# A change to a kernel

A Trainium2 kernel in raw Bass. Each change is traced through the code before it is run; then its result is given, and at the end why.

## The inputs

From the reference program:

~~~python
D_MODEL = 2048
BATCH = 1
SEQ = 256
DEPTH = 1
CHUNK = 64
Q_BLOCK = 128
FOX_HEADS = 8
FOX_HEAD_DIM = 128
FOX_WIDTH = FOX_HEADS * FOX_HEAD_DIM
HG_HEADS = 8
HG_KEY_DIM = 128
HG_VAL_DIM = 128
HG_KW = HG_HEADS * HG_KEY_DIM
HG_VW = HG_HEADS * HG_VAL_DIM
PEER_HEADS = 8
PEER_NKEYS = 128
PEER_EXPERTS = PEER_NKEYS * PEER_NKEYS
PEER_DKEY = 256
PEER_HALF = PEER_DKEY // 2
PEER_TOPK = 16
PEER_TOK_BLOCK = 128
EPS = 1e-6
SPLIT_SIZES = (FOX_WIDTH, FOX_WIDTH, FOX_WIDTH, FOX_HEADS,
               HG_KW, HG_KW, HG_VW, HG_VW,
               D_MODEL, D_MODEL)
N_IN = sum(SPLIT_SIZES)
kernel_name = "fox_hgrn2_peer_gated_hybrid"
_drawn_inputs = setup_inputs
def setup_inputs(seed: int = 0) -> dict:
    key = jax.random.key(seed)
    ks = jax.random.split(key, 16)
    f32 = jnp.float32
    nrm = lambda k, shape, s: (jax.random.normal(k, shape, f32) * s)
    return {
        "x": nrm(ks[0], (BATCH, SEQ, D_MODEL), 1.0),
        "norm1_g": 1.0 + nrm(ks[1], (DEPTH, D_MODEL), 0.02),
        "w_in": nrm(ks[2], (DEPTH, D_MODEL, N_IN), D_MODEL ** -0.5),
        "fox_f_bias": 2.0 + nrm(ks[3], (DEPTH, FOX_HEADS), 0.1),
        "hg_lb_logits": nrm(ks[4], (DEPTH + 1, HG_KW), 0.1),
        "hg_norm_g": 1.0 + nrm(ks[5], (DEPTH, HG_VW), 0.02),
        "w_a_up": nrm(ks[6], (DEPTH, FOX_WIDTH, D_MODEL), FOX_WIDTH ** -0.5),
        "w_b_up": nrm(ks[7], (DEPTH, HG_VW, D_MODEL), HG_VW ** -0.5),
        "w_o": nrm(ks[8], (DEPTH, D_MODEL, D_MODEL), D_MODEL ** -0.5),
        "norm2_g": 1.0 + nrm(ks[9], (DEPTH, D_MODEL), 0.02),
        "peer_wq": nrm(ks[10], (DEPTH, D_MODEL, PEER_HEADS * PEER_DKEY), D_MODEL ** -0.5),
        "peer_keys": nrm(ks[11], (DEPTH, PEER_HEADS, 2, PEER_NKEYS, PEER_HALF), PEER_HALF ** -0.5),
        "peer_u": nrm(ks[12], (DEPTH, PEER_EXPERTS, D_MODEL), D_MODEL ** -0.5),
        "peer_v": nrm(ks[13], (DEPTH, PEER_EXPERTS, D_MODEL), (PEER_HEADS * PEER_TOPK) ** -0.5),
        "norm_f_g": 1.0 + nrm(ks[14], (D_MODEL,), 0.02),
    }
def setup_inputs(seed=0):
    import zlib
    import numpy as np
    out = dict(_drawn_inputs(seed))
    spreads = {}
    factors = {'norm1_g': 4.518,
     'fox_f_bias': 3.882,
     'hg_lb_logits': 8.0,
     'hg_norm_g': 21.357,
     'norm2_g': 64.0,
     'norm_f_g': 7.763}
    for name, (base, spread) in spreads.items():
        noise = np.random.default_rng([zlib.crc32(name.encode()), seed]).standard_normal(out[name].shape)
        drawn = base * np.exp(spread * noise) if base else spread * noise
        out[name] = __import__('jax').numpy.asarray(drawn.astype(out[name].dtype))
    for name, factor in factors.items():
        out[name] = (out[name] * factor).astype(out[name].dtype)
    return out
~~~

## The kernel

This version passes the check below. Parts that the changes do not touch are left out, as marked.

~~~python
import numpy as np
import concourse.bass as bass
from concourse import mybir
from contextlib import ExitStack
P = 128
S = 256
NT = S // P
D = 2048
KD = D // P
H = 8
HW = H * P
GW = 512
# ... lines 13 to 15 left out
TOPK = 16
NSEL = H * TOPK
# ... lines 18 to 23 left out
G_HQF, G_HIG, G_FQK, G_FV, G_GA, G_AUP, G_GB, G_WO, G_WQ, G_END = 0, 4, 8, 12, 14, 18, 22, 30, 34, 38
# ... lines 25 to 27 left out
    return (HW if narrow else D) // P // UK
UNIT0 = [sum(units_of(i) for i in range(g)) for g in range(G_END + 1)]
# ... lines 30 to 45 stand in the diff
    uses = [("vectors", 0)] + [(f"h{n}", n % 2) for n in range(4)]
    for lv in range(MASKED):
# ... lines 48 to 50 left out
    for pair in range(4):
# ... lines 52 to 60 left out
def use_number(name):
    half, count = half_of(name), 0
    for other, h in USES:
# ... lines 64 to 69 stand in the diff
class Chain:
    def __init__(self, engine, sem):
        self.engine, self.sem, self.n, self.turn = engine, sem, 0, 0
    def link(self, instruction):
        self.n += 1
        instruction.then_inc(self.sem, 1)
        self.engine.wait_ge(self.sem, self.n + self.turn)
    def enter(self, i, links):
        self.turn, self.start, self.links = i * links, self.n, links
    def leave(self, turns):
        assert self.n - self.start == self.links, (self.n - self.start, self.links)
        self.n, self.turn = self.start + self.links * turns, 0
def build(nc, x, norm1_g, w_in, fox_f_bias, hg_lb_logits, hg_norm_g, w_a_up, w_b_up, w_o, norm2_g,
          peer_wq, peer_keys, peer_u, v_gather, v_dense, norm_f_g, out):
    fp32, u32, f32r = mybir.dt.float32, mybir.dt.uint32, mybir.dt.float32r
    ALU, ACT, AX = mybir.AluOpType, mybir.ActivationFunctionType, mybir.AxisListType
    ds = bass.ds
# ... lines 87 to 94 left out
    u_rows = peer_u.rearrange("l e d -> (l e) d")
    ctx = ExitStack()
    with ctx:
        def sb(name, shape, dt=fp32):
            return ctx.enter_context(nc.sbuf_tensor(name, shape, dt))
        def sem(name):
            return ctx.enter_context(nc.semaphore(name))
# ... lines 102 to 105 left out
        wff = sb("wff", [P, KD, H])
        wff_hi, wff_lo = sb("wff_hi", [P, KD, H], f32r), sb("wff_lo", [P, KD, H], f32r)
        ff_bias = sb("ff_bias", [H, 1])
        c_tok = sb("c_tok", [P, NT, H])
        lb = sb("lb", [P, 4, H])
# ... lines 111 to 119 stand in the diff
        def at(name, kib, shape, dt=fp32):
            return nc.alloc_sbuf_tensor_at(name, [P, *shape], dt, offset=arena_at + int(kib * 1024))
        X = at("X", 0, [NT, D])
        hT_hi = at("hT_hi", 16, [KD, S], f32r)
        hT_lo = at("hT_lo", 32, [KD, S], f32r)
        raw = at("raw", 48, [2, UK, GW])
# ... lines 126 to 132 stand in the diff
        ob_hi = at("ob_hi", 112, [H, S], f32r)
        ob_lo = at("ob_lo", 120, [H, S], f32r)
        Z2 = at("Z2", 128, [16 * S])
        h2T_lo = at("h2T_lo", 128, [KD, S], f32r)
        ya_hi = at("ya_hi", 128, [H, S], f32r)
# ... lines 138 to 140 left out
        T2 = at("T2", 168, [16 * S])
        A2 = at("A2", 184, [3 * HW])
        masks = at("masks", 196, [LEVELS, P])
        weight_of1 = at("weight_of1", 32, [P, P])
        weight_of = [[at(f"weight_of0_{q}", kib, [P // PIECES, P]) for q, kib in enumerate((16, 128, 144, 168))],
# ... lines 146 to 149 left out
        gain_f = at("gain_f", 16, [D])
        starts = [at(f"starts{n}", kib, [CW]) for n, kib in enumerate((123, 125.5, 195, 197.5, 165.5))]
        ff_room = at("ff_room", 200, [2 * KB])
        room = [0]
        def carve(name, *shape, dt=fp32):
# ... lines 155 to 161 stand in the diff
        spot = [0]
        def spare(name, *shape, dt=fp32):
# ... lines 164 to 166 left out
        topv, topf, topi = spare("topv", 16, TOPK), spare("topf", 16, TOPK), spare("topi", 16, TOPK, dt=u32)
        best = spare("best", NT, NSEL)
        expert = at("expert", 200, [NT, NSEL], u32)
        bpos, bposf, rest = spare("bpos", 3, NSEL, dt=u32), spare("bposf", 3, NSEL), spare("rest", 2 * P)
        ij = spare("ij", NT, 2, NSEL)
# ... lines 172 to 182 left out
        level = [T2[:, 0:8 * S], T2[:, 8 * S:16 * S]]
        hg_gain = T2[:, 0:HW]
        prob = T2[:, 2 * HW:2 * HW + 2 * 384].rearrange("p (a s) -> p a s", a=2)
        probT = T2[:, 3 * HW:3 * HW + 2 * 384].rearrange("p (a s) -> p a s", a=2)
        squares = T2[:, 0:4 * GW].rearrange("p (a n) -> p a n", n=GW)
        gain2 = T1[:, 0:D]
        cand, hot = T2[:, 0:2 * S], T2[:, 2 * S:4 * S]
        attn = A2[:, 0:2 * HW].rearrange("p (u s) -> p u s", s=P)
        attn_across = A2[:, 2 * HW:3 * HW].rearrange("p (h s) -> p h s", s=P)
        yaT = A2[:, 0:2 * HW].rearrange("p (h s) -> p h s", h=H)
        keys_sb = A2[:, 0:2 * HW].rearrange("p (u d) -> p u d", d=P)
        ff = T2[0:H, 0:4 * S].rearrange("p (n s) -> p n s", s=S)
        neg_c = ff_room[0:H, 0:S]
        iota_p = ff_room[:, S:S + P]
        acc = ctx.enter_context(nc.psum_tensor("acc", [P, 2, 2 * GW], fp32))
        scr = ctx.enter_context(nc.psum_tensor("scr", [P, 2, 2 * GW], fp32))
# ... lines 199 to 201 left out
        unit_done, group_done = sem("unit_done"), sem("group_done")
        acc_free = [sem("acc_free0"), sem("acc_free1")]
        scr_ready = [sem("scr_ready0"), sem("scr_ready1")]
        scr_free = [sem("scr_free0"), sem("scr_free1")]
        consts_ready, pool_step, dve_step = sem("consts_ready"), sem("pool_step"), sem("dve_step")
        squared, mean_ready, root_ready, normed = sem("squared"), sem("mean_ready"), sem("root_ready"), sem("normed")
        r_ready, h2_ready = sem("r_ready"), sem("h2_ready")
# ... lines 209 to 222 left out
        ga_ready, gb_ready, gb_used = sem("ga_ready"), sem("gb_ready"), sem("gb_used")
        merged_hi, merged_split = sem("merged_hi"), sem("merged_split")
        keys_in, gain2_in, gain_f_in, keys_copied, q_copied = sem("keys_in"), sem("gain2_in"), sem("gain_f_in"), sem("keys_copied"), sem("q_copied")
        h_used = sem("h_used")
        shifted, gate_exp, expert_ready = sem("shifted"), sem("gate_exp"), sem("expert_ready")
# ... lines 228 to 237 stand in the diff
        e_hi_ready, e_ready, v_hi_ready, v_ready, v_used = (
            sem("e_hi_ready"), sem("e_ready"), sem("v_hi_ready"), sem("v_ready"), sem("v_used"))
# ... lines 240 to 242 left out
        def _(sp):
# ... lines 244 to 247 left out
            def load(src, cols, m, u, wait=True):
                if wait:
                    sp.wait_ge(lo_ready, u - 1)
                    sp.sem_inc(granted_w, 1)
                sp.dma_start(raw[:, m % 2, :, :], src[:, m * UK:(m + 1) * UK, cols]).then_inc(raw_landed[m % 2], 16)
# ... lines 253 to 257 left out
            for m in range(4):
                load(w_in_d, slice(COL_HQ, COL_HQ + GW), m, m, wait=m >= 2)
            sp.dma_start(wff[:, :, :], w_in_d[:, :, COL_FF:COL_FF + H]).then_inc(small_in, 16)
# ... lines 261 to 292 left out
        def _(pool):
            g = nc.gpsimd
            steps = Chain(pool, pool_step)
# ... lines 296 to 323 left out
            for lv in range(LEVELS):
# ... lines 325 to 331 left out
                if lv < LEVELS - 2:
                    last = g.tensor_tensor(e_up, b_up, ref, ALU.subtract)
# ... lines 334 to 338 left out
                           ).then_inc(hg_gain_in, 16)
            pool.wait_ge(ya_split, 2)
# ... lines 341 to 376 stand in the diff
                    pool.wait_ge(v_used, 2 * P // PIECES)
                    pool.dma_start(gain_f[:, :], norm_f_g.rearrange("(l f) -> l f", l=1).partition_broadcast(P)
                                   .rearrange("q l f -> q (l f)")).then_inc(gain_f_in, 16)
                if s == CRING - 1:
                    pool.wait_ge(scattered, 2 + NT * P // SC)
                if s >= CRING:
                    pool.wait_ge(x_added, s - CRING + 1)
                pool.sem_inc(granted, 1)
# ... lines 385 to 388 left out
        def _(act):
            a = nc.scalar
            def hi(g, m, i=0, per=0):
# ... lines 392 to 395 left out
                a.activation(w_hi[:, m % 2, :, :], raw[:, m % 2, :, :], ACT.Copy).then_inc(hi_ready, 1)
# ... lines 397 to 400 left out
            a.activation(N1[:, 1, :], X[:, 1, :], ACT.Square, accum_out=stat[:, 0, 1:2]).then_inc(squared, 1)
# ... lines 402 to 404 left out
            def split_hi(name, to, ready):
                half = half_of(name)
                act.wait_ge(scr_ready[half], use_number(name))
                a.activation(to, scr[:, half, :].rearrange("p (k s) -> p k s", k=to.shape[1]),
                             ACT.Copy).then_inc(ready, 1)
# ... lines 410 to 414 left out
            a.activation(lb[:, 0:2, :], lb[:, 2:4, :], ACT.Exp).then_inc(lb_exp, 1)
# ... lines 416 to 463 left out
            def exps(pair):
                for n in range(4 * pair, 4 * pair + 4):
# ... lines 466 to 469 left out
                    a.activation(p, p, ACT.Exp, bias=fstat[:, 0, n:n + 1],
                                 accum_out=fstat[:, 1, n:n + 1]).then_inc(exp_ready, 1)
# ... lines 472 to 503 left out
            for n in range(4):
# ... lines 505 to 511 left out
                act.sem_inc(acc_free[0], 1)
            def hi_merged(n):
                act.wait_ge(gb_used, 2 + n)
# ... lines 515 to 524 left out
            def square_x(n):
                act.wait_ge(normed, 4 + n + 1)
                for t in range(NT):
                    done = 1 + NT * n + t
                    act.wait_ge(squared, done)
                    a.activation(squares[:, done % 4, :], X[:, t, n * GW:(n + 1) * GW], ACT.Square,
                                 accum_out=stat[:, 5, 4 * t + n:4 * t + n + 1]).then_inc(squared, 1)
# ... lines 532 to 546 left out
            for t in range(NT):
                a.activation(N1[:, t, :], N1[:, t, :], ACT.Copy, scale=stat[:, 3, t:t + 1]).then_inc(h2_ready, 1)
            hi(G_WQ + 1, 2)
            hi(G_WQ + 1, 3)
# ... lines 551 to 602 stand in the diff
                    act.wait_ge(v_used, 4 * pair - 4)
                q, at0 = 2 * pair // (P // PIECES), 2 * pair % (P // PIECES)
                for t in range(NT):
                    last = a.activation(e_hi[:, pair % 2, t, :],
                                        weight_of[t][q][:, at0:at0 + 2, :].rearrange("p a s -> p (a s)"), ACT.Copy)
                last.then_inc(e_hi_ready, 1)
            high_e(0)
            for n in range(BLOCKS):
# ... lines 611 to 613 left out
                a.activation(v_hi[:, n % 2, :], v_raw[n % RAWS][:, :], ACT.Copy).then_inc(v_hi_ready, 1)
# ... lines 615 to 617 left out
            for n in range(NT):
                act.wait_ge(y_summed, n + 1)
                a.activation(junk, X[:, n, :], ACT.Square, accum_out=stat[:, 0, n:n + 1]).then_inc(squared, 1)
# ... lines 621 to 624 left out
        def _(dve):
# ... lines 626 to 632 stand in the diff
            def lo(g, m):
# ... lines 634 to 639 left out
            def inverse_root(n, width, count):
                m, root, r, s = (stat[:, k, 0:n] for k in (1, 2, 3, 4))
                v.tensor_scalar(m, stat[:, 0, 0:n], 1.0 / width, EPS, ALU.mult, ALU.add).then_inc(mean_ready, 1)
# ... lines 643 to 648 left out
            def lo_h(n, second=False):
                half = scratch(f"h2{n}" if second else f"h{n}")
                done, to_hi, to_lo = (4 + n + 1, h2T_hi, h2T_lo) if second else (n + 1, hT_hi, hT_lo)
                dve.wait_ge(h_hi_ready, done)
# ... lines 653 to 655 left out
                dve.wait_ge(h_ready, done)
                dve.sem_inc(scr_free[half], 1)
            half = scratch("vectors")
            link(v.tensor_copy(vecT[:, :], scr[:, half, 0:16]))
            dve.sem_inc(scr_free[half], 1)
# ... lines 661 to 686 left out
            def copy_group(g, to):
                dve.wait_ge(group_done, g + 1)
                src = acc[:, g % 2, :]
                if len(to.shape) == 3:
                    src = src.rearrange("p (t n) -> p t n", t=NT)
# ... lines 692 to 903 left out
            def times_ya(n):
                dve.wait_ge(group_done, G_AUP + n + 1)
                dve.wait_ge(ga_ready, n + 1)
                part = T1[:, n * 2 * GW:(n + 1) * 2 * GW]
# ... lines 908 to 941 left out
            def add_yb(n):
# ... lines 943 to 946 left out
                part = T1[:, n * 2 * GW:(n + 1) * 2 * GW]
# ... lines 948 to 976 left out
            def add_residual(n):
                dve.wait_ge(group_done, G_WO + n + 1)
                cols = slice(n * GW, (n + 1) * GW)
                part = X[:, :, cols]
                link(v.tensor_tensor(part, part, acc[:, n % 2, :].rearrange("p (t n) -> p t n", t=NT), ALU.add))
                dve.sem_inc(acc_free[n % 2], 1)
                dve.wait_ge(gain2_in, 16)
                v.tensor_tensor(N1[:, :, cols], part, gain2[:, cols].unsqueeze(1).to_broadcast([P, NT, GW]),
                                ALU.mult).then_inc(normed, 1)
# ... lines 986 to 1003 left out
            dve.sem_inc(r_ready, 1)
            def top16(values, src, indices):
                w = src.shape[1]
                link(v.max(values[:, 0:8], src))
                v.max_index(indices[:, 0:8], values[:, 0:8], src)
                link(v.match_replace(rest[:, 0:w], values[:, 0:8], src, -3.0e38))
# ... lines 1010 to 1042 stand in the diff
                dve.sem_inc(q_copied, 1)
# ... lines 1044 to 1057 stand in the diff
                copy_q(n - 1)
                lo(G_WQ + n, 2)
                copy_scores(n - 1)
                if n < 3:
                    top_keys(0, 2 * n - 2)
                lo(G_WQ + n, 3)
# ... lines 1064 to 1092 stand in the diff
                dve.wait_ge(gate_exp, t + 1)
# ... lines 1094 to 1106 stand in the diff
                dve.wait_ge(ij_landed, t + 1)
                v.tensor_copy(ijT[:, t, :, :], scr[:, 0, 0:2 * P].rearrange("p (c s) -> p c s", c=2)
                              ).then_inc(ij_ready, 1)
                dve.wait_ge(ij_ready, t + 1)
            def copy_gate(t):
                dve.wait_ge(gate_landed, t + 1)
# ... lines 1113 to 1141 stand in the diff
                for t in range(NT):
                    last = v.tensor_tensor(e_lo[:, pair % 2, t, :],
                                           weight_of[t][q][:, at0:at0 + 2, :].rearrange("p a s -> p (a s)"),
                                           e_hi[:, pair % 2, t, :].bitcast(fp32), ALU.subtract)
                last.then_inc(e_ready, 1)
            def add_start(s):
# ... lines 1148 to 1151 left out
                v.scalar_tensor_tensor(out=X[:, t, 0:CW], in0=starts[s % CRING][:, :], scalar=weight[:, t, k:k + 1],
                                       in1=X[:, t, 0:CW], op0=ALU.mult, op1=ALU.add).then_inc(x_added, 1)
# ... lines 1154 to 1164 left out
            dve.wait_ge(x_added, NT * NSEL)
            y = [acc[:, :, :].rearrange("p a n -> p (a n)"), scr[:, :, :].rearrange("p a n -> p (a n)")]
            dve.wait_ge(v_used, 2 * BLOCKS)
            for t in range(NT):
                v.tensor_tensor(X[:, t, CW:D], y[t][:, 0:DW], X[:, t, CW:D], ALU.add).then_inc(y_summed, 1)
# ... lines 1170 to 1172 left out
            for n in range(2 * NT):
                t, cols = n // 2, slice(n % 2 * D // 2, (n % 2 + 1) * D // 2)
                v.scalar_tensor_tensor(out=X[:, t, cols], in0=X[:, t, cols], scalar=stat[:, 3, t:t + 1],
                                       in1=gain_f[:, cols], op0=ALU.mult, op1=ALU.mult).then_inc(y_ready, 1)
        @block.tensor
        def _(pe):
            t_ = nc.tensor
            def enter(name):
                if use_number(name) > 1:
                    pe.wait_ge(scr_free[half_of(name)], use_number(name) - 1)
                return half_of(name)
            def done(name, last):
                last.then_inc(scr_ready[half_of(name)], 1)
            def transposed_unit(g, m, src, i=0, per=0):
# ... lines 1187 to 1191 left out
                for k in range(UK):
                    kk = m * UK + k
                    for f in range(FB):
                        to, cols = acc[:, g % 2, f * S:(f + 1) * S], slice(f * P, (f + 1) * P)
# ... lines 1196 to 1202 left out
            def natural_unit(g, m, src, i=0, per=0):
# ... lines 1204 to 1208 left out
                for k in range(UK):
                    kk = m * UK + k
                    for t in range(NT):
                        to, cols = acc[:, g % 2, t * GW:(t + 1) * GW], slice(t * P, (t + 1) * P)
# ... lines 1213 to 1306 left out
            def logits(pair):
                half = enter(f"qk{pair}")
                for b in range(2):
                    h = 2 * pair + b
                    for t in range(NT):
                        at0, width = b * GW + (0, P)[t], (t + 1) * P
                        to = scr[:, half, at0:at0 + width]
# ... lines 1314 to 1415 left out
            def turn_ij(t):
                if t:
                    pe.wait_ge(ij_ready, t)
                pe.wait_ge(expert_ready, 4 * t + 4)
                for c in range(2):
                    last = t_.transpose(scr[:, 0, c * P:(c + 1) * P], ij[:, t, c, :], ident[:, :])
                last.then_inc(ij_landed, 1)
# ... lines 1423 to 1451 stand in the diff
                e_cols = slice(n % 2 * P, (n % 2 + 1) * P)
                for c in range(2):
                    pe.wait_ge(v_ready, 2 * n + c + 1)
                    for t in range(NT):
                        flat = (acc, scr)[t][:, :, :].rearrange("p a n -> p (a n)")
                        eh, el = e_hi[:, n // 2 % 2, t, e_cols], e_lo[:, n // 2 % 2, t, e_cols]
                        for at0, end in VPIECES[c]:
                            to, cols = flat[:, at0:end], slice(at0, end)
# ... lines 1460 to 1484 left out
~~~

## The check

Each version is built for the chip and then run in the instruction-level simulator with its race detector on. The run must end, and the outputs must be finite and agree with the reference within bounds. A version can fail by a data race, a semaphore race, a deadlock, NaN or inf, wrong values, a read of memory that it has not written, or a refusal by the build. The simulator fills memory that was never written with NaN and refuses most reads of bytes that still belong to an earlier tile.

## Change 1, to the kernel above

~~~diff
--- before.py
+++ after.py
@@ -30,16 +30,21 @@
 LEVELS = 8
 MASKED = LEVELS - 1
 SLOTS = 8
-ROUNDS = H * TOPK // SLOTS
+GATHERS = NT * NSEL
+FOUR = 4
+GROUPS = GATHERS // FOUR
 SC = 4
 CW = 640
 DW = D - CW
 VHALF = (slice(0, 768), slice(768, DW))
 VPIECES = (((0, 512), (512, 768)), ((768, 1024), (1024, DW)))
 BLOCKS = P
+BATCHES = P // SC
 CRING = 5
 RAWS = 3
 PIECES = 4
+SPREAD_FROM, SPREAD_TWICE = 44, 52
+IJ_GROUP = 56
 NEG = -1.0e30
 TANH_A, TANH_B = 0.7978845608028654, 0.044715
 def scratch_uses():
@@ -64,6 +69,12 @@
         count += h == half
         if other == name:
             return count
+def on_pool(q):
+    return q % FOUR == FOUR - 1 and q != GATHERS - 1
+def spread(g):
+    twice = 2 * max(0, g - SPREAD_TWICE)
+    first = max(0, min(g, SPREAD_TWICE) - SPREAD_FROM) + twice
+    return range(first, first + (g >= SPREAD_FROM) + (g >= SPREAD_TWICE))
 def halves(a, size):
     blocks = a.rearrange("p (n u h) -> p n u h", u=2, h=size // 2)
     return blocks[:, :, 0, :], blocks[:, :, 1, :]
@@ -111,9 +122,7 @@
         stat = sb("stat", [P, 6, 16])
         fstat = sb("fstat", [P, 3, 16])
         iota16 = sb("iota16", [P, TOPK])
-        stage = sb("stage", [P, 2, SLOTS], u32)
         gsum = sb("gsum", [P, 2, H])
-        ij_stage = sb("ij_stage", [P, 2, SC])
         KB = 256
         arena_at = (nc.sbuf_base + 31) // 32 * 32
         sb("arena", [P, 202 * KB])
@@ -126,7 +135,7 @@
         w_hi = at("w_hi", 64, [2, UK, GW], f32r)
         w_lo = at("w_lo", 80, [2, UK, GW], f32r)
         slots = at("slots", 32, [SLOTS, D])
-        scores = at("scores", 16, [NT, 16, P])
+        scores = [at("scores0", 16, [16, P]), at("scores1", 160, [16, P])]
         Z1 = at("Z1", 96, [16 * S])
         h2T_hi = at("h2T_hi", 96, [KD, S], f32r)
         N1 = at("N1", 112, [NT, D])
@@ -155,7 +164,7 @@
             lo, room[0] = room[0], room[0] + int(np.prod(shape)) * 4
             assert room[0] <= 16 * 1024
             return nc.alloc_sbuf_tensor_at(name, [P, *shape], dt, offset=arena_at + 96 * 1024 + lo)
-        weight, gate, hid = carve("weight", NT, NSEL), carve("gate", NSEL), carve("hid", 3, NSEL)
+        weight, gate, hid = carve("weight", NT, NSEL), carve("gate", NSEL), carve("hid", 4, NSEL)
         ijT, gateT = carve("ijT", NT, 2, P), carve("gateT", NT, P)
         hot_a, hot_b = carve("hot_a", 2, SC, P), carve("hot_b", 2, SC, P)
         hot_a1 = at("hot_a1", 160, [4, SC, P])
@@ -228,10 +237,11 @@
         granted, granted_w = sem("granted"), sem("granted_w")
         row_landed = [sem(f"row_landed{j}") for j in range(SLOTS)]
         row_used = [sem(f"row_used{j}") for j in range(SLOTS)]
+        h2_rows, product_ready = sem("h2_rows"), sem("product_ready")
         tanh_in, tanh_ready, weight_ready = sem("tanh_in"), sem("tanh_ready"), sem("weight_ready")
         ij_landed, ij_ready, gate_landed, gateT_ready = sem("ij_landed"), sem("ij_ready"), sem("gate_landed"), sem("gateT_ready")
         a_dist, a_ready, b_hot_ready, hot_used, scattered = (
-            sem("a_dist"), [sem("a_ready0"), sem("a_ready1_even"), sem("a_ready1_odd")], sem("b_hot_ready"), sem("hot_used"), sem("scattered"))
+            sem("a_dist"), [sem("a_ready0"), sem("a_ready1_pool"), sem("a_ready1_dve"), sem("a_ready1_act")], sem("b_hot_ready"), sem("hot_used"), sem("scattered"))
         start_landed = [sem(f"start_landed{j}") for j in range(CRING)]
         x_added = sem("x_added")
         v_landed = [sem(f"v_landed{j}") for j in range(RAWS)]
@@ -341,36 +351,35 @@
             pool.dma_start(keys_sb, keys_d).then_inc(keys_in, 16)
             pool.wait_ge(merged_split, 4)
             pool.dma_start(gain2, norm2_g.partition_broadcast(P).rearrange("q l f -> q (l f)")).then_inc(gain2_in, 16)
-            for t in range(NT):
-                for pair in range(4):
-                    pool.wait_ge(expert_ready, 4 * t + pair + 1)
-                    first_round = t * ROUNDS + pair * ROUNDS // 4
-                    with pool.Fori(0, ROUNDS // 8) as i:
-                        steps.enter(i, 2)
-                        for side in range(2):
-                            steps.link(g.tensor_copy(stage[:, side, :], expert[:, t, ds(
-                                pair * NSEL // 4 + (2 * i + side) * SLOTS, SLOTS)]))
-                            for j in range(SLOTS):
-                                if t == 0 and pair == 0 and side == 0 and j == 2:
-                                    pool.wait_ge(group_done, G_END)
-                                pool.wait_ge(row_used[j], 1 + first_round + 2 * i + side)
-                                pool.sem_inc(granted, 1)
-                                pool.indirect_dma_start(
-                                    slots[:, j, :], None, u_rows,
-                                    bass.IndirectOffsetOnAxis(ap=stage[:, side, j:j + 1], axis=0)
-                                ).then_inc(row_landed[j], 16)
-                        steps.leave(ROUNDS // 8)
-            with pool.Fori(0, P // SC // 4) as i:
-                steps.enter(i, 2)
-                for side in range(2):
-                    pool.wait_ge(hot_used, P // SC - 1 + 2 * (2 * i + side))
-                    steps.link(g.tensor_copy(ij_stage[:, side, :], ijT[:, 1, 0, ds((2 * i + side) * 2 * SC, SC)]))
-                    pool.sem_inc(granted, 1)
-                    for c in range(SC):
-                        last = g.tensor_scalar(hot_a1[:, 2 * side, c, :], iota_p, ij_stage[:, side, c:c + 1], None,
-                                               ALU.is_equal)
-                    last.then_inc(a_ready[1], 1)
-                steps.leave(P // SC // 4)
+            def gather(q):
+                t, k, j = q // NSEL, q % NSEL, q % SLOTS
+                if k % (2 * TOPK) == 0:
+                    pool.wait_ge(expert_ready, q // (2 * TOPK) + 1)
+                if q == 2:
+                    pool.wait_ge(group_done, G_END)
+                if q >= SLOTS:
+                    pool.wait_ge(row_used[j], q // SLOTS)
+                pool.sem_inc(granted, 1)
+                pool.indirect_dma_start(slots[:, j, :], None, u_rows,
+                                        bass.IndirectOffsetOnAxis(ap=expert[:, t, k:k + 1], axis=0)
+                                        ).then_inc(row_landed[j], 16)
+            def product(q):
+                j = q % SLOTS
+                pool.wait_ge(row_landed[j], 16 * (q // SLOTS + 1))
+                g.tensor_tensor(slots[:, j, :], slots[:, j, :], N1[:, q // NSEL, :], ALU.mult).then_inc(product_ready, 1)
+            pool.wait_ge(h2_ready, NT)
+            for n in range(GROUPS):
+                for q in range(FOUR * n, FOUR * n + FOUR):
+                    gather(q)
+                if n:
+                    product(FOUR * n - 1)
+            for n in range(0, BATCHES, 2):
+                pool.wait_ge(hot_used, BATCHES + n - 1)
+                pool.sem_inc(granted, 1)
+                for c in range(SC):
+                    last = g.tensor_scalar(hot_a1[:, n % 4, c, :], iota_p, ijT[:, 1, 0, n * SC + c:n * SC + c + 1], None,
+                                           ALU.is_equal)
+                last.then_inc(a_ready[1], 1)
             pool.wait_ge(h_used, 2)
             for s in range(NT * NSEL):
                 if s == NSEL:
@@ -551,52 +560,67 @@
             with act.Fori(0, 2) as i:
                 for m in range(4):
                     hi(G_WQ + 2, m, i, 4)
-            def scatter_out(t, n, done, pieces):
-                act.wait_ge(hot_used, 2 + done + 1)
-                src = acc[:, n % 2, 0:SC * P].rearrange("p (s a) -> p s a", a=P)
+            def rows_to_psum(t):
+                act.wait_ge(h2_ready, NT)
                 if t:
-                    a.activation(weight_of1[:, :, ds(pieces, SC)].rearrange("p a s -> p s a"), src, ACT.Copy
+                    for q in range(NSEL - SLOTS, NSEL):
+                        if not on_pool(q):
+                            act.wait_ge(row_used[q % SLOTS], q // SLOTS + 1)
+                for half in range(2):
+                    if t == 0:
+                        act.wait_ge(acc_free[half], 1 + G_END // 2)
+                    a.activation(acc[:, half, :], N1[:, t, half * 2 * GW:(half + 1) * 2 * GW], ACT.Copy
+                                 ).then_inc(h2_rows, 1)
+            def sum_product(q):
+                act.wait_ge(product_ready, q // FOUR + 1)
+                row = slots[:, q % SLOTS, :]
+                a.activation(row, row, ACT.Copy, accum_out=hid[:, q // NSEL, q % NSEL:q % NSEL + 1]
+                             ).then_inc(row_used[q % SLOTS], 1)
+            def weight_curves(t):
+                act.wait_ge(shifted, t + 1)
+                a.activation(gate[:, :], gate[:, :], ACT.Exp).then_inc(gate_exp, 1)
+                act.wait_ge(tanh_in, t + 1)
+                a.activation(hid[:, 2, :], hid[:, 2, :], ACT.Tanh).then_inc(tanh_ready, 1)
+            def scatter_out(t, n):
+                act.wait_ge(hot_used, 2 + t * BATCHES + n + 1)
+                src = scr[:, n % 2, SC * P:2 * SC * P].rearrange("p (s a) -> p s a", a=P)
+                tokens = slice(n * SC, (n + 1) * SC)
+                if t:
+                    a.activation(weight_of1[:, :, tokens].rearrange("p a s -> p s a"), src, ACT.Copy
                                  ).then_inc(scattered, 1)
                     return
                 for q in range(PIECES):
                     w = P // PIECES
-                    to = weight_of[t][q][:, :, ds(pieces, SC)].rearrange("p a s -> p s a")
+                    to = weight_of[t][q][:, :, tokens].rearrange("p a s -> p s a")
                     last = a.activation(to, src[:, :, q * w:(q + 1) * w], ACT.Copy)
                 last.then_inc(scattered, 1)
-            def hot_first(t, side, n, made):
-                act.wait_ge(hot_used, P // SC - 1 + n if t else 1 + n)
-                to = (hot_a, hot_a1)[t]
+            def hot_first(t, n):
+                act.wait_ge(hot_used, BATCHES + n - 1 if t else 1 + n)
+                to = hot_a1[:, n % 4, :, :] if t else hot_a[:, n % 2, :, :]
                 for c in range(SC):
-                    last = a.activation(to[:, side, c, :], iota_p, ACT.Abs, scale=-1.0,
-                                        bias=ijT[:, t, 0, ds(n * SC + c, 1)])
+                    last = a.activation(to[:, c, :], iota_p, ACT.Abs, scale=-1.0,
+                                        bias=ijT[:, t, 0, n * SC + c:n * SC + c + 1])
                 last.then_inc(a_dist, 1)
-                act.wait_ge(a_dist, 1 + made)
-                a.activation(to[:, side, :, :], to[:, side, :, :], ACT.Relu, scale=-1.0,
-                             bias=1.0).then_inc(a_ready[2 * t], 1)
-            for t in range(NT):
-                act.wait_ge(shifted, t + 1)
-                a.activation(gate[:, :], gate[:, :], ACT.Exp).then_inc(gate_exp, 1)
-                act.wait_ge(tanh_in, t + 1)
-                a.activation(hid[:, 1, :], hid[:, 1, :], ACT.Tanh).then_inc(tanh_ready, 1)
-                if t == 0:
+                act.wait_ge(a_dist, BATCHES + n // 4 + 1 if t else n + 1)
+                a.activation(to, to, ACT.Relu, scale=-1.0, bias=1.0).then_inc(a_ready[3 if t else 0], 1)
+            rows_to_psum(0)
+            for i in range(GROUPS):
+                if i == GROUPS // 2 - 1:
+                    rows_to_psum(1)
+                if i < GROUPS - 1:
+                    sum_product(FOUR * i + FOUR - 1)
+                if i == GROUPS // 2 + 1:
+                    weight_curves(0)
                     act.wait_ge(ij_ready, 1)
-                    with act.Fori(0, P // SC // 4) as i:
-                        for k in range(4):
-                            n = 4 * i + k
-                            hot_first(0, k % 2, n, n)
-                            scatter_out(0, k, n, n * SC)
-            hot_first(1, 1, 1, P // SC)
-            def four_batches(i, last=False):
-                for k in range(4):
-                    n = 4 * i + k
-                    if k == 0:
-                        hot_first(1, 3, n + 3, P // SC + 1 + 2 * i)
-                    if k == 2 and not last:
-                        hot_first(1, 1, n + 3, P // SC + 2 + 2 * i)
-                    scatter_out(1, k % 2, P // SC + n, n * SC)
-            with act.Fori(0, P // SC // 4 - 1) as i:
-                four_batches(i)
-            four_batches(P // SC // 4 - 1, True)
+                for n in spread(i):
+                    hot_first(0, n)
+                    scatter_out(0, n)
+            weight_curves(1)
+            act.wait_ge(ij_ready, 2)
+            for n in range(BATCHES):
+                if n % 4 == 0:
+                    hot_first(1, n + 3)
+                scatter_out(1, n)
             act.wait_ge(scattered, 2 + NT * P // SC)
             def high_e(pair):
                 if pair >= 2:
@@ -626,7 +650,7 @@
             v = nc.vector
             steps = Chain(dve, dve_step)
             link = steps.link
-            for free in (*acc_free, *row_used, gb_used):
+            for free in (*acc_free, gb_used):
                 dve.sem_inc(free, 1)
             for free in (hot_used, scattered):
                 dve.sem_inc(free, 2)
@@ -1010,33 +1034,43 @@
                 link(v.max(values[:, 8:16], rest[:, 0:w]))
                 link(v.max_index(indices[:, 8:16], values[:, 8:16], rest[:, 0:w]))
             def top_keys(t, u):
-                top16(topv[:, u, :], scores[:, t, u, :], topi[:, u, :])
-            def top_pairs(t, pair):
+                top16(topv[:, u, :], scores[t][:, u, :], topi[:, u, :])
+            def select_part(t, pair, part):
                 us, hs = slice(4 * pair, 4 * pair + 4), slice(2 * pair, 2 * pair + 2)
-                link(v.tensor_copy(topf[:, us, :], topi[:, us, :]))
+                ks = slice(2 * pair * TOPK, 2 * (pair + 1) * TOPK)
                 tv = topv[:, us, :].rearrange("p (h c) k -> p h c k", c=2)
                 tf = topf[:, us, :].rearrange("p (h c) k -> p h c k", c=2)
-                cands = cand.rearrange("p (h i j) -> p h i j", i=TOPK, j=TOPK)
-                link(v.tensor_tensor(cands, tv[:, :, 0, :].unsqueeze(3).to_broadcast([P, 2, TOPK, TOPK]),
-                                     tv[:, :, 1, :].unsqueeze(2).to_broadcast([P, 2, TOPK, TOPK]), ALU.add))
-                ks = slice(2 * pair * TOPK, 2 * (pair + 1) * TOPK)
-                for h in range(2):
+                if part < 4:
+                    top_keys(t, 4 * pair + part)
+                if part == 4:
+                    link(v.tensor_copy(topf[:, us, :], topi[:, us, :]))
+                    cands = cand.rearrange("p (h i j) -> p h i j", i=TOPK, j=TOPK)
+                    link(v.tensor_tensor(cands, tv[:, :, 0, :].unsqueeze(3).to_broadcast([P, 2, TOPK, TOPK]),
+                                         tv[:, :, 1, :].unsqueeze(2).to_broadcast([P, 2, TOPK, TOPK]), ALU.add))
+                if part in (4, 5):
+                    h = part - 4
                     kh = slice((2 * pair + h) * TOPK, (2 * pair + h + 1) * TOPK)
                     top16(best[:, t, kh], cand[:, h * S:(h + 1) * S], bpos[:, 0, kh])
-                v.tensor_scalar(bpos[:, 1, ks], bpos[:, 0, ks], 4, None, ALU.logical_shift_right)
-                link(v.tensor_scalar(bpos[:, 2, ks], bpos[:, 0, ks], TOPK - 1, None, ALU.bitwise_and))
-                link(v.tensor_copy(bposf[:, 0:2, ks], bpos[:, 1:3, ks]))
-                hots = hot.rearrange("p (m i) -> p m i", i=TOPK)
-                hot4 = hot.rearrange("p (h m i) -> p h m i", m=TOPK, i=TOPK)
-                for c in range(2):
+                if part == 6:
+                    v.tensor_scalar(bpos[:, 1, ks], bpos[:, 0, ks], 4, None, ALU.logical_shift_right)
+                    link(v.tensor_scalar(bpos[:, 2, ks], bpos[:, 0, ks], TOPK - 1, None, ALU.bitwise_and))
+                    link(v.tensor_copy(bposf[:, 0:2, ks], bpos[:, 1:3, ks]))
+                if part in (6, 7):
+                    c = part - 6
+                    hots = hot.rearrange("p (m i) -> p m i", i=TOPK)
+                    hot4 = hot.rearrange("p (h m i) -> p h m i", m=TOPK, i=TOPK)
                     link(v.tensor_tensor(hots, bposf[:, c, ks].unsqueeze(2).to_broadcast([P, 2 * TOPK, TOPK]),
                                          iota16[:, :].unsqueeze(1).to_broadcast([P, 2 * TOPK, TOPK]), ALU.is_equal))
                     link(v.tensor_tensor(hot4, hot4, tf[:, :, c, :].unsqueeze(2).to_broadcast([P, 2, TOPK, TOPK]),
                                          ALU.mult))
                     link(v.tensor_reduce(ij[:, t, c, ks], hots, AX.X, ALU.add))
-                link(v.scalar_tensor_tensor(out=bposf[:, 2, ks], in0=ij[:, t, 0, ks], scalar=float(P),
-                                            in1=ij[:, t, 1, ks], op0=ALU.mult, op1=ALU.add))
-                v.tensor_copy(expert[:, t, ks], bposf[:, 2, ks]).then_inc(expert_ready, 1)
+                if part == 7:
+                    link(v.scalar_tensor_tensor(out=bposf[:, 2, ks], in0=ij[:, t, 0, ks], scalar=float(P),
+                                                in1=ij[:, t, 1, ks], op0=ALU.mult, op1=ALU.add))
+                    v.tensor_copy(expert[:, t, ks], bposf[:, 2, ks]).then_inc(expert_ready, 1)
+            def later_part(n):
+                pairs = n // 8 + 1
+                select_part(pairs // 4, pairs % 4, n % 8)
             def copy_q(n):
                 copy_group(G_WQ + n, T2[:, D + n % 2 * 2 * GW:D + (n % 2 + 1) * 2 * GW])
                 copied(G_WQ + n)
@@ -1044,14 +1078,10 @@
             def copy_scores(n):
                 half = scratch(f"score{n}")
                 for t in range(NT):
-                    link(v.tensor_scalar(scores[:, t, 4 * n:4 * n + 4, :],
+                    link(v.tensor_scalar(scores[t][:, 4 * n:4 * n + 4, :],
                                          scr[:, half, t * GW:(t + 1) * GW].rearrange("p (u n) -> p u n", n=P),
                                          stat[:, 3, t:t + 1], None, ALU.mult))
                 dve.sem_inc(scr_free[half], 1)
-            def select(t, pair):
-                for u in range(4 * pair, 4 * pair + 4):
-                    top_keys(t, u)
-                top_pairs(t, pair)
             for n in range(1, 4):
                 lo(G_WQ + n, 0)
                 lo(G_WQ + n, 1)
@@ -1064,29 +1094,38 @@
                 if n < 3:
                     top_keys(0, 2 * n - 1)
                 else:
-                    top_pairs(0, 0)
+                    for part in range(4, 8):
+                        select_part(0, 0, part)
             copy_q(3)
+            later_part(0)
+            later_part(1)
             copy_scores(3)
-            def hot_second(t, side, n):
-                dve.wait_ge(hot_used, t * P // SC + 1 + n)
+            later_part(2)
+            def hot_second(t, n):
+                dve.wait_ge(hot_used, t * BATCHES + 1 + n)
                 for c in range(SC):
-                    token = ds(n * SC + c, 1)
-                    last = v.tensor_scalar(hot_b[:, side, c, :], iota_p, ijT[:, t, 1, token], gateT[:, t, token],
+                    token = slice(n * SC + c, n * SC + c + 1)
+                    last = v.tensor_scalar(hot_b[:, n % 2, c, :], iota_p, ijT[:, t, 1, token], gateT[:, t, token],
                                            ALU.is_equal, ALU.mult)
                 last.then_inc(b_hot_ready, 1)
-            def dots(t, first, n, between=None):
-                with dve.Fori(0, n) as i:
-                    for j in range(SLOTS):
-                        if between is not None and j % 2 == 0:
-                            between(i, j // 2)
-                        dve.wait_ge(row_landed[j], (t * ROUNDS + first + 1 + i) * 16)
-                        v.scalar_tensor_tensor(out=slots[:, j, :], in0=slots[:, j, :], scalar=1.0, in1=N1[:, t, :],
-                                               op0=ALU.mult, op1=ALU.mult,
-                                               accum_out=hid[:, 0, ds((i + first) * SLOTS + j, 1)]
-                                               ).then_inc(row_used[j], 1)
+            def hot_first(n):
+                dve.wait_ge(hot_used, BATCHES + n - 1)
+                v.tensor_tensor(hot_a1[:, n % 4, :, :], iota_p.unsqueeze(1).to_broadcast([P, SC, P]),
+                                ijT[:, 1, 0, n * SC:(n + 1) * SC].unsqueeze(2).to_broadcast([P, SC, P]),
+                                ALU.is_equal).then_inc(a_ready[2], 1)
+            def dot(q):
+                t, k, j = q // NSEL, q % NSEL, q % SLOTS
+                row = N1[:, t, :]
+                if k >= 2:
+                    dve.wait_ge(h2_rows, 2 * t + 2)
+                    row = acc[:, :, :].rearrange("p a n -> p (a n)")
+                dve.wait_ge(row_landed[j], 16 * (q // SLOTS + 1))
+                v.scalar_tensor_tensor(out=slots[:, j, :], in0=slots[:, j, :], scalar=1.0, in1=row,
+                                       op0=ALU.mult, op1=ALU.mult, accum_out=hid[:, t, k:k + 1]
+                                       ).then_inc(row_used[j], 1)
             def weights(t):
                 for j in range(SLOTS):
-                    dve.wait_ge(row_used[j], 1 + (t + 1) * ROUNDS)
+                    dve.wait_ge(row_used[j], (t + 1) * NSEL // SLOTS)
                 g3 = gate[:, :].rearrange("p (h k) -> p h k", h=H)
                 b3 = best[:, t, :].rearrange("p (h k) -> p h k", h=H)
                 v.tensor_tensor(g3, b3, b3[:, :, 0:1].to_broadcast([P, H, TOPK]), ALU.subtract).then_inc(shifted, 1)
@@ -1094,13 +1133,13 @@
                 link(v.tensor_reduce(gsum[:, 0, :], g3, AX.X, ALU.add))
                 link(v.reciprocal(gsum[:, 1, :], gsum[:, 0, :]))
                 link(v.tensor_tensor(g3, g3, gsum[:, 1, :].unsqueeze(2).to_broadcast([P, H, TOPK]), ALU.mult))
-                z, w = hid[:, 0, :], hid[:, 1, :]
+                z, w = hid[:, t, :], hid[:, 2, :]
                 link(v.tensor_tensor(w, z, z, ALU.mult))
                 link(v.tensor_scalar(w, w, TANH_A * TANH_B, TANH_A, ALU.mult, ALU.add))
                 v.tensor_tensor(w, w, z, ALU.mult).then_inc(tanh_in, 1)
                 dve.wait_ge(tanh_ready, t + 1)
-                link(v.scalar_tensor_tensor(out=hid[:, 2, :], in0=w, scalar=1.0, in1=z, op0=ALU.add, op1=ALU.mult))
-                v.scalar_tensor_tensor(out=weight[:, t, :], in0=hid[:, 2, :], scalar=0.5, in1=gate[:, :],
+                link(v.scalar_tensor_tensor(out=hid[:, 3, :], in0=w, scalar=1.0, in1=z, op0=ALU.add, op1=ALU.mult))
+                v.scalar_tensor_tensor(out=weight[:, t, :], in0=hid[:, 3, :], scalar=0.5, in1=gate[:, :],
                                        op0=ALU.mult, op1=ALU.mult).then_inc(weight_ready, 1)
                 dve.wait_ge(weight_ready, t + 1)
             def copy_ij(t):
@@ -1113,29 +1152,30 @@
                 v.tensor_copy(gateT[:, t, :], scr[:, 1, 0:P]).then_inc(gateT_ready, 1)
                 dve.wait_ge(gateT_ready, t + 1)
             dve.wait_ge(h2_ready, NT)
-            for pair in range(4):
-                dots(0, pair * ROUNDS // 4, ROUNDS // 8)
-                select(*((0, pair + 1) if pair < 3 else (1, 0)))
-                dots(0, (2 * pair + 1) * ROUNDS // 8, ROUNDS // 8)
-            weights(0)
-            dve.sem_inc(h_used, 1)
-            dots(1, 0, 2)
-            copy_ij(0)
-            copy_gate(0)
-            select(1, 1)
-            dots(1, 2, 3)
-            select(1, 2)
-            dots(1, 5, 2)
-            select(1, 3)
-            dots(1, 7, 1)
-            copy_ij(1)
-            dots(1, 8, 8, lambda i, k: hot_second(0, k % 2, 4 * i + k))
+            for i in range(GROUPS):
+                for q in range(FOUR * i, FOUR * i + FOUR):
+                    if not on_pool(q):
+                        dot(q)
+                    if q % FOUR == 1 and i + 3 < IJ_GROUP:
+                        later_part(i + 3)
+                if i == GROUPS // 2 - 1:
+                    copy_ij(0)
+                if i == GROUPS // 2 + 1:
+                    weights(0)
+                    dve.sem_inc(h_used, 1)
+                if i == GROUPS // 2 + 2:
+                    copy_gate(0)
+                if i == IJ_GROUP:
+                    copy_ij(1)
+                for n in spread(i):
+                    hot_second(0, n)
             weights(1)
             dve.sem_inc(h_used, 1)
             copy_gate(1)
-            with dve.Fori(0, P // SC // 2) as i:
-                for k in range(2):
-                    hot_second(1, k, 2 * i + k)
+            for n in range(BATCHES):
+                if n % 4 == 1:
+                    hot_first(n)
+                hot_second(1, n)
             def low_e(pair):
                 dve.wait_ge(e_hi_ready, pair + 1)
                 q, at0 = 2 * pair // (P // PIECES), 2 * pair % (P // PIECES)
@@ -1423,29 +1463,29 @@
             def turn_gate(t):
                 pe.wait_ge(weight_ready, t + 1)
                 t_.transpose(scr[:, 1, 0:P], weight[:, t, :], ident[:, :]).then_inc(gate_landed, 1)
-            def scatter(t, side, n, half_n=0, place=0):
-                pe.wait_ge(scattered, t * P // SC + 1 + n)
-                pe.wait_ge(*((a_ready[1 + side], 1 + half_n) if t else (a_ready[0], 1 + n)))
-                pe.wait_ge(b_hot_ready, t * P // SC + 1 + n)
+            def scatter(t, n):
+                pe.wait_ge(scattered, t * BATCHES + 1 + n)
+                if t == 0:
+                    pe.wait_ge(a_ready[0], n + 1)
+                else:
+                    pe.wait_ge(a_ready[(1, 2, 1, 3)[n % 4]], n // 2 + 1 if n % 2 == 0 else n // 4 + 1)
+                pe.wait_ge(b_hot_ready, t * BATCHES + 1 + n)
                 for c in range(SC):
-                    last = t_.matmul(acc[:, side, c * P:(c + 1) * P], hot_b[:, side, c, :],
-                                     hot_a1[:, place, c, :] if t else hot_a[:, side, c, :],
+                    last = t_.matmul(scr[:, n % 2, (SC + c) * P:(SC + c + 1) * P], hot_b[:, n % 2, c, :],
+                                     hot_a1[:, n % 4, c, :] if t else hot_a[:, n % 2, c, :],
                                      start=True, stop=True)
                 last.then_inc(hot_used, 1)
             pe.wait_ge(scr_free[0], use_number("score2"))
             pe.wait_ge(scr_free[1], use_number("score3"))
-            pe.wait_ge(acc_free[0], 1 + G_END // 2)
-            pe.wait_ge(acc_free[1], 1 + G_END // 2)
             turn_ij(0)
             turn_gate(0)
-            turn_ij(1)
-            with pe.Fori(0, P // SC // 2) as i:
-                for side in range(2):
-                    scatter(0, side, 2 * i + side)
+            for n in range(BATCHES):
+                if n == spread(IJ_GROUP)[0]:
+                    turn_ij(1)
+                scatter(0, n)
             turn_gate(1)
-            with pe.Fori(0, P // SC // 4) as i:
-                for k in range(4):
-                    scatter(1, k % 2, 4 * i + k, 2 * i + k // 2, k)
+            for n in range(BATCHES):
+                scatter(1, n)
             pe.wait_ge(scattered, 2 + NT * P // SC)
             for n in range(BLOCKS):
                 pe.wait_ge(e_ready, n // 2 + 1)
~~~

### Trace

1. Hunks in order.
   - Constants: adds GROUPS=64, BATCHES=32, SPREAD_FROM/TWICE=44/52 and IJ_GROUP=56.
   - Helpers: adds `on_pool` and `spread`.
   - Buffers: `stage` and `ij_stage` go. `scores` becomes two tiles at 16 and 160 KiB. `hid` grows to 4 planes.
   - Semaphores: `h2_rows` and `product_ready` are new, and `a_ready` has four entries.
   - Pool: unrolled gathers, products for q%4==3, and even batches of `hot_a1`.
   - Act: `rows_to_psum` into acc, `sum_product`, and scatters interleaved from group 44.
   - DVE: `row_used` loses its seed. The select work is cut into eight parts, interleaved with `dot`. `hot_first` is new.
   - PE: scatter writes the upper bank of each scr half, and `turn_ij(1)` moves inside the loop.

2. Helpers by hand. `spread(44)` is range(0,1) and `spread(51)` is range(7,8). `spread(52)` gives 8,9, `spread(56)` gives 16,17 and `spread(63)` gives 30,31. All 32 batches are covered once. `on_pool` holds for q=3,7,...,251, which is 63 rows. Pool's `product(FOUR * n - 1)` for n=1..63 covers the same rows, and so does Act's `sum_product` for i<63. Row 255 goes to DVE. The sets agree.

3. Ring waits. `pool.wait_ge(row_used[j], q // SLOTS)` has no seed, and the seed was removed from DVE. Gather 8 waits for 1 and gather 128 for 16. `weights(0)` waits for (0+1)*128//8=16 and `weights(1)` for 32, both matching. `row_used[7]` has two writers: Act up to q=247 (31 increments), then DVE for q=255. Gather 255 waits for 31 before the row lands, so the writers are ordered.

4. Can Pool and Act block each other? Gather(4n+3) needs the row of q=4n-5 used. Its product was issued in group n-1, and Act's sum depends only on that product. Gathers 4n..4n+2 need DVE dots from two groups back. No cycle appears.

5. Expert indices. `later_part(n)` for n=0..2 runs before the loop, then i+3 for i=0..52 reaches n=55. Pair p completes at n=8p-1, which is i=8p-4: i=4 for pair 1, i=28 for (1,0), i=52 for (1,3). Gather 32p waits for `q // (2 * TOPK) + 1` = p+1 in group 8p. Each index is made four groups early, and gather 32 follows `expert_ready`=2.

6. acc as a row store. Act first waits `acc_free[half]` for 1+19=20, all DVE evacuations. DVE waits `h2_rows` at 2t+2 from k=2. Before rewriting acc for t=1, Act waits for rows 120..127 that DVE handles, so the last reads of t=0 are finished. Rows 128 and 129 use N1. One PSUM input (in1) beside an SBUF in0 is legal, since the Trainium skill's PSUM page allows a VectorE instruction one tensor input from PSUM. The Pool product touches only SBUF, so the page's ban on GpSimd in PSUM is kept.

7. scr banks. Scatter writes columns 512..1023 of half n%2, the second 2 KiB bank. `copy_ij` and `copy_gate` read columns from 0, the first bank. PE waits `scattered` at 1+n with seed 2, so scatter n needs `scatter_out(n-2)`, the last reader of that half's bank. The banks are safe.

8. `turn_ij(1)` stands before scatter 16, since `spread(56)[0]`=16. DVE runs `copy_ij(1)` at i=56 before `spread(56)`, and batches 14,15 were issued at i=55. PE can reach it. The new `hot_first` and Pool batches wait `hot_used` ≥31 or more, past 29 scatters, hence past `copy_ij(1)`. `a_ready` counts: n=2 waits for 2 on Pool, n=5 for 2 on DVE, n=7 for 2 on Act. Those agree.

9. Memory under the earlier scatters. `scatter_out(0, n)` now starts at Act's group 44, while selection for t=1 lasts until i=52. The pieces of `weight_of[0]` lie at 16, 128, 144 and 168 KiB, each [32,128] fp32 = 16 KiB. Piece 0 covers 16..32. `scores0` at 16..24 has its last read at part 3 of (0,3), n=19, i=16. `scores1` sits at 160..168, outside every piece. The scores are safe. The occupants of 160..168 before `copy_scores` are in lines left out, so nothing is claimed about them.

10. Piece 3 covers 168..184, which is exactly `T2 = at("T2", 168, [16 * S])`. The selection scratch is `cand, hot = T2[:, 0:2 * S], T2[:, 2 * S:4 * S]`, namely 168..170 and 170..172 KiB. Is that scratch idle from group 44? At i=44 DVE runs `later_part(47)`, part 7 of (1,2), before `hot_second(0,0)`. Then i=45..48 run parts 0..3 of (1,3), which do not touch `cand`. At i=49 `later_part(52)` is part 4 of (1,3) and writes all 512 elements of `cand`. Parts 6 and 7 write `hot` at i=51 and 52. The scratch is live after scattering starts.

11. Overlap in elements. `weight_of[t][q][:, :, tokens]` writes a*128 + 4n..4n+3 for a=0..31. For n=2 and a=0 those are elements 8..11 of T2, inside `cand`. Rows a=1..3 also fall in `cand`, and rows 4..7 in `hot`.

12. Does any wait order Act's `scatter_out(0,2)` with DVE's `cand` write at i=49?
    - DVE's last `hot_used` wait before it is `hot_second(0,4)` at i=48, needing 5. With seed 2 that means scatter 2 is done, and scatter 2 waited `scattered` ≥3. Only `scatter_out(0,0)` is proved.
    - Through the ring: part 52 follows dot(197). Gather 197 follows gather 195 on Pool, which waited `row_used[3]` ≥24, the sum of q=187. Act does that at i=46 before `spread(46)`=batch 2. Only batches 0 and 1 are proved.
    - No wait by Act on selection state precedes batch 2. `ij_ready` ≥1 is the t=0 copy, and `b_hot_ready` reaches Act only through `hot_used`, from DVE's i=46.
    Act's write of batch 2 and DVE's write of `cand` are therefore unordered on the same bytes. So are batches 3 and 4, and later ones against `top16` reads and `hot`.

13. Even the ordered part is damaged. Batches 0 and 1 wrote tokens 0..7 of experts' rows 96..99 before i=49, and `cand` overwrites them. `high_e` later reads those bytes through `weight_of[t][q]`. Values would be wrong too.

14. `hid`: 0.5 KiB more in the 16 KiB carve area. The visible carves are 1+0.5+2+2+1+4+4=14.5 KiB, under the assert. `hid` planes 0/1 hold dots, 2/3 hold curves; the t=0 and t=1 uses do not cross. `weights(0)` at i=33 meets Act's `weight_curves(0)` at i=33.

15. Weighing. Queues, counts and banks close. The fault is T2: the old order finished all selection before any t=0 scatter, and the new spread begins eight groups before it ends. The conflict has no ordering edge on any schedule, so the race detector should meet it at group 49, ahead of a value comparison. Wrong values rank second. The forecast is a data race between Act's `scatter_out` into `weight_of0_3` and DVE's `cand`/`hot`.

Verdict before the run: it fails with a data race (chance of passing: 6 in 100).

### Result

The version failed with a data race.

~~~text
RaceCondition: Single-core race (core 0)
WRITE(T2_69) without proper synchronization with prior op WRITE(weight_of0_3_76) which is Activation instruction #287, but this WRITE is only synchronized with Activation instructions through #283.
Prior Instruction I-4514 : ACT Activation out=[dt.float32@weight_of0_3_76_set+8:[[4096, 128], [1, 4], [128, 32]]] in=[dt.float32@scr_set+608:[[2048, 128], [128, 4], [1, 32]], 0, 1, 0] func=ActivationFunctionType.Copy  update:S[scattered]++1
Current Instruction I-7503 : DVE TensorTensor wait:S[dve_step]>=341 out=[dt.float32@T2_69_set:[[4096, 128], [1, 512]]] in=[dt.float32@topv_99_set+192:[[256, 128], [32, 2], [1, 16], [0, 16]], dt.float32@topv_99_set+208:[[256, 128], [32, 2], [0, 16], [1, 16]]] op=AluOpType.add  update:S[dve_step]++1
~~~

## Trying a fix

Steps 10 to 12 found it: I-7503 is part 4 writing 512 elements of `cand` in T2_69; I-4514 is `scatter_out(0, 2)` into weight_of0_3_76, synchronized only through #283. `hot` shares the fault. Selection needs scratch outside `weight_of`: its own `scores` block, 2 KiB and dead after part 3.

~~~diff
--- before.py
+++ after.py
@@ -1037,4 +1037,5 @@
                 top16(topv[:, u, :], scores[t][:, u, :], topi[:, u, :])
             def select_part(t, pair, part):
+                cand = hot = scores[t][:, 4 * pair:4 * pair + 4, :].rearrange("p u n -> p (u n)")
                 us, hs = slice(4 * pair, 4 * pair + 4), slice(2 * pair, 2 * pair + 2)
                 ks = slice(2 * pair * TOPK, 2 * (pair + 1) * TOPK)
~~~

Parts 0 to 3 finish reading a block before part 4 writes it; `cand` dies in part 5 and `hot` starts in part 6, all behind linked DVE steps. `scores1` lies outside every piece, and `scores0` is finished at group 20. `hot_a1` reuses 160 KiB only after `copy_ij(1)`. No space or count changes. The remaining risk is an overlap in left-out lines, or a later fault that the race hid. Chance of passing: 82 in 100.

The patched version passed the check.

The run confirms that the race is gone and no later fault shows in the simulator; the patched version was not run on a chip. The patch cures the fault without new waits and keeps the early scatters. "all behind linked DVE steps" is too wide: `v.max_index(indices[:, 0:8], values[:, 0:8], src)` carries no link, and the linked `match_replace` behind it on the same engine covers it. The old `T2` views remain, and no printed line of the patched version uses them.

## Why change 1 failed

Two engines' accesses to the same SBUF bytes need an ordering edge where at least one of them is a write. The code's aliased addresses and the message show such a pair without one.

In the passing kernel `select(1, 3)` preceded the first `hot_second(0, ...)`, and every scatter waits on `b_hot_ready`, so the overlap was harmless.

A chip would be harmed: besides the unordered pair, `cand` overwrites weights of batches 0 and 1 that `high_e` later reads. The wrong values were not run.

The trace in hindsight. The forecast was right, and steps 10 and 11 hold.

Step 12 is false in one branch: "Only `scatter_out(0,0)` is proved". The `hot_used` wait for 5 proves scatter 2, whose `a_ready[0]` wait for 3 proves the Relu of batch 2. On Act's in-order queue that proves batches 0 and 1. The ring branch gave the same bound.

Step 4 says that "Act's sum depends only on that product". That is its only semaphore wait, but in Act's queue the sum also stands behind `rows_to_psum(1)`, `weight_curves(0)` and the earlier `scatter_out` calls, which wait on DVE or PE. The finding of no cycle stands, since the patched version, with the same queues, ran to its end.

Step 6 says "all DVE evacuations". The count of 20 holds, but `act.sem_inc(acc_free[0], 1)` shows that Act supplies some increments.

Step 9 left the earlier occupants of 160 to 168 KiB open because lines are left out. The patched version keeps `scores1` there and passes, which settles it for the simulator. Step 13's overwrite disappears, since `cand` and `hot` no longer lie in `T2`.

To carry over. When a change starts a producer earlier, compare the byte range of its destination with every view of aliased scratch that is still read or written from then on, while the produced data are needed, such as `cand` and `hot` inside `T2`. Then follow the waits to the exact batch that they prove.
